# Rotary K/Q chain moved earlier: rope copies, low parts and stores, and the Strassen operand sums, reordered on the ACT, DVE, Pool and SP queues

A Trainium2 kernel in raw Bass, reviewed for correctness before it was run.

## The reference

~~~python
import jax, jax.numpy as jnp
from jax import lax
import numpy as np
D_MODEL = 1024
BATCH = 1
SEQ = 1024
DEPTH = 1
MEM_LEN = 256
EPS = 1e-6
CONV_WIDTH = 3
A_WIDTH = D_MODEL // 2
HEAD_DIM = 64
ATTN_WIDTH = D_MODEL // 2
N_Q_HEADS = ATTN_WIDTH // HEAD_DIM
N_KV_HEADS = N_Q_HEADS // 4
KV_WIDTH = N_KV_HEADS * HEAD_DIM
WINDOW = 128
BLOCK = 128
ROPE_THETA = 500000.0
ROT_DIM = HEAD_DIM // 4
MEM_HEADS = 4
MEM_HEAD_DIM = D_MODEL // 8
MEM_WIDTH = MEM_HEADS * MEM_HEAD_DIM
N_BRANCHES = 3
IN_SIZES = (A_WIDTH, A_WIDTH, A_WIDTH, A_WIDTH,
            ATTN_WIDTH, KV_WIDTH, KV_WIDTH, ATTN_WIDTH,
            MEM_WIDTH, MEM_WIDTH,
            N_BRANCHES * D_MODEL)
IN_WIDTH = sum(IN_SIZES)
kernel_name = "hybrid_gated_conv_swa_memxattn_block"
def rms_norm(x, g):
    xf = x.astype(jnp.float32)
    y = xf * lax.rsqrt(jnp.mean(xf * xf, axis=-1, keepdims=True) + EPS)
    return (y * g.astype(jnp.float32)).astype(x.dtype)
def partial_rope(t, pos):
    half = ROT_DIM // 2
    inv_freq = jnp.power(jnp.float32(ROPE_THETA), -jnp.arange(half, dtype=jnp.float32) * (2.0 / ROT_DIM))
    ang = pos.astype(jnp.float32)[:, None] * inv_freq[None, :]
    cos = jnp.cos(ang)[None, :, None, :]
    sin = jnp.sin(ang)[None, :, None, :]
    tr = t[..., :ROT_DIM].astype(jnp.float32)
    t1, t2 = tr[..., :half], tr[..., half:]
    rot = jnp.concatenate([t1 * cos - t2 * sin, t2 * cos + t1 * sin], axis=-1).astype(t.dtype)
    return jnp.concatenate([rot, t[..., ROT_DIM:]], axis=-1)
def short_gated_conv(b, c, u, w_conv):
    s = u.shape[1]
    cu = jnp.pad(c * u, ((0, 0), (1, 1), (0, 0)))
    y = cu[:, :s] * w_conv[0] + cu[:, 1:s + 1] * w_conv[1] + cu[:, 2:] * w_conv[2]
    return b * y
def window_attention_with_sink(q, k, v, sink):
    bsz, s, hq, dh = q.shape
    hkv = k.shape[2]
    grp = hq // hkv
    nb = s // BLOCK
    qb = q.reshape(bsz, nb, BLOCK, hkv, grp, dh)
    pad = ((0, 0), (BLOCK, BLOCK), (0, 0), (0, 0))
    kp = jnp.pad(k, pad).reshape(bsz, nb + 2, BLOCK, hkv, dh)
    vp = jnp.pad(v, pad).reshape(bsz, nb + 2, BLOCK, hkv, dh)
    kw = jnp.concatenate([kp[:, :nb], kp[:, 1:nb + 1], kp[:, 2:]], axis=2)
    vw = jnp.concatenate([vp[:, :nb], vp[:, 1:nb + 1], vp[:, 2:]], axis=2)
    qpos = jnp.arange(nb)[:, None] * BLOCK + jnp.arange(BLOCK)[None, :]
    kpos = (jnp.arange(nb)[:, None] - 1) * BLOCK + jnp.arange(3 * BLOCK)[None, :]
    valid = ((jnp.abs(qpos[:, :, None] - kpos[:, None, :]) <= WINDOW)
             & (kpos >= 0)[:, None, :] & (kpos < s)[:, None, :])
    scores = jnp.einsum('bnqhgd,bnkhd->bnhgqk', qb, kw,
                        preferred_element_type=jnp.float32) * (dh ** -0.5)
    scores = jnp.where(valid[None, :, None, None], scores, -jnp.inf)
    sink_l = sink.astype(jnp.float32).reshape(hkv, grp)[None, None, :, :, None, None]
    m = jnp.maximum(jnp.max(scores, axis=-1, keepdims=True), sink_l)
    p = jnp.exp(scores - m)
    p = p / (jnp.sum(p, axis=-1, keepdims=True) + jnp.exp(sink_l - m))
    out = jnp.einsum('bnhgqk,bnkhd->bnqhgd', p.astype(v.dtype), vw)
    return out.reshape(bsz, s, hq * dh)
def memory_cross_attention(q, mk, mv):
    dm = q.shape[-1]
    scores = jnp.einsum('bshd,bmhd->bhsm', q, mk,
                        preferred_element_type=jnp.float32) * (dm ** -0.5)
    p = jax.nn.softmax(scores, axis=-1)
    out = jnp.einsum('bhsm,bmhd->bshd', p.astype(mv.dtype), mv)
    return out.reshape(q.shape[0], q.shape[1], -1)
def hybrid_layer(x, mem, g_pre, w_in, w_conv, attn_sink, g_mem, w_mem_kv,
                 w_up_a, w_up_b, w_up_m, w_out, g_post):
    bsz, s, d = x.shape
    h = rms_norm(x, g_pre)
    proj = h @ w_in
    idx = list(np.cumsum(IN_SIZES)[:-1])
    (a_b, a_c, a_x, a_z, b_q, b_k, b_v, b_z, m_q, m_z, gate_logits) = jnp.split(proj, idx, axis=-1)
    ya = short_gated_conv(a_b, a_c, a_x, w_conv) * jax.nn.silu(a_z)
    ua = ya @ w_up_a
    pos = jnp.arange(s)
    q = partial_rope(b_q.reshape(bsz, s, N_Q_HEADS, HEAD_DIM), pos)
    k = partial_rope(b_k.reshape(bsz, s, N_KV_HEADS, HEAD_DIM), pos)
    v = b_v.reshape(bsz, s, N_KV_HEADS, HEAD_DIM)
    yb = window_attention_with_sink(q, k, v, attn_sink) * jax.nn.silu(b_z)
    ub = yb @ w_up_b
    mn = rms_norm(mem, g_mem)
    mkv = mn @ w_mem_kv
    mk, mv = jnp.split(mkv, 2, axis=-1)
    mlen = mem.shape[1]
    ym = memory_cross_attention(m_q.reshape(bsz, s, MEM_HEADS, MEM_HEAD_DIM),
                                mk.reshape(bsz, mlen, MEM_HEADS, MEM_HEAD_DIM),
                                mv.reshape(bsz, mlen, MEM_HEADS, MEM_HEAD_DIM)) * jax.nn.silu(m_z)
    um = ym @ w_up_m
    gates = jax.nn.sigmoid(gate_logits.astype(jnp.float32)).astype(x.dtype).reshape(bsz, s, N_BRANCHES, d)
    merged = gates[:, :, 0] * ua + gates[:, :, 1] * ub + gates[:, :, 2] * um
    out = merged @ w_out
    return x + rms_norm(out, g_post)
def setup_inputs(seed: int = 0) -> dict:
    key = jax.random.key(seed)
    ks = jax.random.split(key, 14)
    f32 = jnp.float32
    nrm = lambda k, shape, fan_in: jax.random.normal(k, shape, f32) * (fan_in ** -0.5)
    gain = lambda k, shape: 1.0 + 0.05 * jax.random.normal(k, shape, f32)
    return {
        "x": jax.random.normal(ks[0], (BATCH, SEQ, D_MODEL), f32),
        "mem": jax.random.normal(ks[1], (BATCH, MEM_LEN, D_MODEL), f32),
        "g_pre": gain(ks[2], (DEPTH, D_MODEL)),
        "w_in": nrm(ks[3], (DEPTH, D_MODEL, IN_WIDTH), D_MODEL),
        "w_conv": nrm(ks[4], (DEPTH, CONV_WIDTH, A_WIDTH), CONV_WIDTH),
        "attn_sink": 0.5 * jax.random.normal(ks[5], (DEPTH, N_Q_HEADS), f32),
        "g_mem": gain(ks[6], (DEPTH, D_MODEL)),
        "w_mem_kv": nrm(ks[7], (DEPTH, D_MODEL, 2 * MEM_WIDTH), D_MODEL),
        "w_up_a": nrm(ks[8], (DEPTH, A_WIDTH, D_MODEL), A_WIDTH),
        "w_up_b": nrm(ks[9], (DEPTH, ATTN_WIDTH, D_MODEL), ATTN_WIDTH),
        "w_up_m": nrm(ks[10], (DEPTH, MEM_WIDTH, D_MODEL), MEM_WIDTH),
        "w_out": nrm(ks[11], (DEPTH, D_MODEL, D_MODEL), D_MODEL),
        "g_post": gain(ks[12], (DEPTH, D_MODEL)),
    }
def reference(x, mem, g_pre, w_in, w_conv, attn_sink, g_mem, w_mem_kv,
              w_up_a, w_up_b, w_up_m, w_out, g_post):
    for l in range(DEPTH):
        x = hybrid_layer(x, mem, g_pre[l], w_in[l], w_conv[l], attn_sink[l], g_mem[l],
                         w_mem_kv[l], w_up_a[l], w_up_b[l], w_up_m[l], w_out[l], g_post[l])
    return x
_drawn_inputs = setup_inputs
def setup_inputs(seed=0):
    import zlib
    import numpy as np
    out = dict(_drawn_inputs(seed))
    spreads = {}
    factors = {'attn_sink': 64.0, 'g_mem': 8.0, 'w_up_b': 5.012}
    for name, (base, spread) in spreads.items():
        noise = np.random.default_rng([zlib.crc32(name.encode()), seed]).standard_normal(out[name].shape)
        drawn = base * np.exp(spread * noise) if base else spread * noise
        out[name] = __import__('jax').numpy.asarray(drawn.astype(out[name].dtype))
    for name, factor in factors.items():
        out[name] = (out[name] * factor).astype(out[name].dtype)
    return out
~~~

## The kernel before

This version passed the check below.

Parts that the change does not touch are left out, as marked.

~~~python
from contextlib import ExitStack
import numpy as np
import concourse.bass as bass
from concourse import mybir
P = 128
D = 1024
SEQ = 1024
KC = D // P
NB = SEQ // P
HALF = 512
AW = D // 2
AC = AW // P
HEAD = 64
GROUP = 4
HEADS = 8
MEM = 256
MHEADS = 4
WIN = 3 * P
EPS = 1e-6
ROPE_THETA = 500000.0
ROT = HEAD // 4
BANKS = (2, 0, 1)
HC = KC // 2
F32 = mybir.dt.float32
F32R = mybir.dt.float32r
ALU = mybir.AluOpType
ACT = mybir.ActivationFunctionType
AX = mybir.AxisListType
T_K, T_V, T_Q, T_CONV, T_GA, T_ZB, T_MQ, T_GB, T_ZM, T_GM = 0, 1, 2, 6, 22, 30, 34, 38, 46, 50
GATE = (T_GA, T_GB, T_GM)
TILES = [(T_K, T_Q), (T_Q + 1, T_Q + 2), (T_Q + 3, T_V)]
# ... lines 32 to 35 left out
PAIRS = len(TILES)
P_DIRECT, P_SPILL, P_ATT, P_CONV = 3, 3, 4, PAIRS - 2 * AC
SILU = (3, 4, 3 + AC // 2 + KC, 4 + AC // 2 + KC)
P_LAST = PAIRS - 1
ATT_GROUPS = 2 * NB
M_STEPS = 16
B11, T3, T2, T4, B21, T1, B22 = range(7)
H_OF = {"P1": B11, "P2": B21, "P3": B22, "P4": T4, "P5": T1, "P6": T2, "P7": T3}
A11, A12, A21, A22, S1, S2, S4 = range(7)
W_OF = {"P1": A11, "P2": A12, "P3": S4, "P4": A22, "P5": S1, "P6": S2, "P7": A21}
S_NTH = {"P5": 1, "P7": 2, "P6": 3, "P3": 4}
B12 = T1
DIRECT = ("A11", "A12", "A21", "A22")
# ... lines 49 to 57 left out
ORDER = slot_order()
AT = {slot: n for n, slot in enumerate(ORDER)}
NS = len(ORDER)
N_DIRECT = 4 * P_DIRECT
PRODUCTS = [slot for slot in ORDER[N_DIRECT:] if slot[0] != "m"]
BANK_AT = {slot: n for n, slot in enumerate(PRODUCTS)}
SPLITS = (T3, T2, T4, T1)
RING = 4
UPS = 3 * KC
AREA = 14400
X0, B11F, B21F, B12F, B22F, T3F = 0, 8192, 10240, 12288, 0, 2048
COS0, SIN0, SWAP0, QHI0, VR0, VP0 = 4096, 5120, 6144, 0, 12288, 12288
ROTATED = (7168, 2048, 7168, 2048, 3072)
SWAPS = (SWAP0, SWAP0, SWAP0, VP0 + SEQ, SWAP0)
# ... lines 72 to 78 left out
YA_ORDER = (2, 0, 1, 3)
# ... lines 80 to 87 left out
H_BLOCKS = [(idx, j, at + j * HALF) for idx, at in ((B11, B11F), (B21, B21F), (B12, B12F), (B22, B22F))
            for j in range(HC)]
SUM_AT = {T1: B11F, T3: T3F, T2: B12F, T4: B21F}
ROPES = [(0, None), (1, 0), (2, 1), (3, 2), (4, 3)]
V_TILE = 5
TILE_SLOTS = (3, 4, 6, 8, 10, 12)
SWAP_ROWS = [(r + ROT // 2) % ROT if r < ROT else r for r in range(HEAD // 2)]
# ... lines 95 to 106 left out
def hybrid_layer(nc, x, mem, w8, wup, wmem, wout, g_pre, g_mem, g_post, w_conv, sink,
                 cos, sin, mask, ident_in, out):
    ctx = ExitStack()
    with ctx:
        def sb(name, shape, dt=F32):
            return ctx.enter_context(nc.sbuf_tensor(name, shape, dt))
        def psum(name, shape):
            return ctx.enter_context(nc.psum_tensor(name, shape, F32))
        def sem(name):
            return ctx.enter_context(nc.semaphore(name))
        def dram(name, shape):
            return nc.dram_tensor(name, shape, F32, kind="Internal").ap()
        def two_names(name, shape):
            with nc.sbuf_tensor(name, shape, F32) as as_f32:
# ... lines 121 to 228 left out
        sb_landed, yb_made, sm_landed = sem("sb_landed"), sem("yb_made"), sem("sm_landed")
        sum_made = {T3: sem("t3_made"), T2: sem("t2_made"), T4: sem("t4_made"), T1: sem("t1_made")}
        s_made, hi_made, lo_made, slot_done = sem("s_made"), sem("hi_made"), sem("lo_made"), sem("slot_done")
        a_made, b_made, c_made, d_made = sem("a_made"), sem("b_made"), sem("c_made"), sem("d_made")
# ... lines 233 to 266 left out
        def operand(n):
            if n >= NS:
                return spots[:, (n - NS) % 4, :]
            p, name = ORDER[n]
            if p == "m":
# ... lines 272 to 277 left out
        def wait_operand(eng, n):
            if n >= NS:
                g = n - NS
                eng.wait_ge(spot_landed[g % 4], 16 * (PAIRS + g // 4 + 1))
                return
# ... lines 283 to 291 left out
        def _(sp):
            def load_spot(j, p):
# ... lines 294 to 303 left out
                sp.dma_start(spots[:, j, :], src).then_inc(spot_landed[j], 16)
            def store_rope(j):
                c = ROPES[j][1]
                high, low, done = rope_high_at[j].bitcast(F32), rope_low_at[j].bitcast(F32), rope_stored[j]
                sp.wait_ge(rope_lo, j + 1)
                for g in range(2):
                    own, other = slice(g * HEAD, (g + 1) * HEAD), slice((1 - g) * HEAD, (2 - g) * HEAD)
                    if c is None:
                        sp.dma_start(kh_d[own, g, :], high[own, :]).then_inc(done, 16)
                        sp.dma_start(kh_d[other, g, :], high[own, :]).then_inc(done, 16)
                        sp.dma_start(kl_d[own, g, :], low[own, :]).then_inc(done, 16)
                    else:
                        sp.dma_start(q_d[:, own, g, c, :].rearrange("b p q -> p b q"),
                                     high[own, :].rearrange("p (b q) -> p b q", b=NB)).then_inc(done, 16)
                        sp.dma_start(q_d[:, other, g, c, :].rearrange("b p q -> p b q"),
                                     low[own, :].rearrange("p (b q) -> p b q", b=NB)).then_inc(done, 16)
            for b in range(4):
                sp.dma_start(f32(X0 + b * D, D), x[b * P:(b + 1) * P, :]).then_inc(x_landed[b], 16)
            sp.dma_start(ident[:, :], ident_in).then_inc(ident_landed, 16)
            sp.dma_start(gpre[:, :], g_pre).then_inc(ident_landed, 16)
            load_spot(A11, 0)
            load_spot(A21, 0)
            for b in range(4, NB):
                sp.dma_start(f32(X0 + b * D, D), x[b * P:(b + 1) * P, :]).then_inc(x_landed[b], 16)
            load_spot(A12, 0)
            load_spot(A22, 0)
            for dst, src in ((gmem[:, :], g_mem), (wconv[:, :, :], w_conv), (sinkb[:, :], sink), (maskb[:, :], mask)):
                sp.dma_start(dst, src).then_inc(small_landed, 16)
            for j in (A11, A21, A12, A22):
                load_spot(j, 1)
            for g in range(2):
                for part in range(2):
                    row = (1 - g) * HEAD + part * HEAD // 2
                    sp.dma_start(kl_d[row:row + HEAD // 2, g, :], sin[ROT:ROT + HEAD // 2, :]).then_inc(zero_stored, 16)
            sp.wait_ge(x_turned, 2 * KC)
            sp.dma_start(cosb, cos).then_inc(rope_landed, 16)
            sp.dma_start(sinb, sin).then_inc(rope_landed, 16)
            for j in range(4):
                load_spot(j, 2)
            load_spot(A11, 3)
            load_spot(A12, 3)
            store_rope(0)
            load_spot(A21, 3)
            load_spot(A22, 3)
            store_rope(1)
            def store_raw(p, side, half, made):
                if p in SILU:
                    sp.wait_ge(silu_made, silu_block(p, {(0, 0): 0, (1, 0): 1, (1, 1): 2, (0, 1): 3}[side, half]) + 1)
                else:
                    sp.wait_ge(made, p - P_DIRECT + 1)
                sp.dma_start(raw_d[TILES[p][side] - T_GA][:, half * HALF:(half + 1) * HALF],
                             raw_block(side, half)).then_inc(raw_stored[2 * side + half], 16)
            def load_block(i):
                first = min(max(i - 1, 0), NB - 3) * P
                if i == 0:
                    for j in range(len(ROPES) - 1):
                        wait_stored(sp, j)
                    sp.wait_ge(zero_stored, 16 * 4)
                    sp.dma_start(q_stack_f32[:, :, 0:GROUP - 1, :], q_d[0][:, :, 0:GROUP - 1, :]).then_inc(q_landed, 16)
                else:
                    sp.wait_ge(scored, 8 * i)
                    sp.dma_start(q_stack_f32, q_d[i]).then_inc(q_landed, 16)
                sp.dma_start(kwin_hi_f32, kh_d[:, :, first:first + WIN]).then_inc(kh_landed, 16)
                sp.dma_start(kwin_lo_f32, kl_d[:, :, first:first + WIN]).then_inc(kl_landed, 16)
            def last_queries():
                j = len(ROPES) - 1
                high, low = rope_high_at[j].bitcast(F32), rope_low_at[j].bitcast(F32)
                wait_stored(sp, 2)
                sp.wait_ge(rope_lo, j + 1)
                for g in range(2):
                    own, other = slice(g * HEAD, (g + 1) * HEAD), slice((1 - g) * HEAD, (2 - g) * HEAD)
                    sp.dma_start(q_stack_f32[own, g, GROUP - 1, :], high[own, 0:P]).then_inc(q_landed, 16)
                    sp.dma_start(q_stack_f32[other, g, GROUP - 1, :], low[own, 0:P]).then_inc(q_landed, 16)
            def load_sb(i):
                if i == 0:
                    for j in range(4):
                        sp.wait_ge(raw_stored[j], 16 * 2)
                else:
# ... lines 382 to 418 left out
                if not P_SPILL <= p < P_CONV:
                    return
                late = p in SILU
                if step == ("P5" if late else "P2"):
                    store_raw(p, 0, 0, c11)
                elif step == ("next P2" if late else "P4"):
                    store_raw(p, 1, 0, c21)
                elif step == ("next P6" if late else "P5"):
                    store_raw(p, 1, 1, c22)
                elif step == ("next P7" if late else "P3"):
                    store_raw(p, 0, 1, c12)
            def load_gate(g):
                if g == 0:
                    sp.wait_ge(mscored, 2 * NB)
                elif g == 1:
                    sp.wait_ge(mpv_done, NB)
                elif g - 2 < KC:
                    sp.wait_ge(up_taken, g - 1)
                else:
                    sp.wait_ge(merged_done, g - 1 - KC)
                sp.dma_start(gate_of(g), raw_d[GATE[g // KC] + g % KC - T_GA]).then_inc(gate_landed[g % 2], 16)
            for p, name in ORDER[N_DIRECT:]:
                if p == "m":
                    if name + 4 < M_STEPS:
                        load_m(name + 4)
                    if name == M_STEPS - 1:
                        load_mq(0)
                        load_sm(0)
                    continue
                gr, i = p - P_ATT, p - P_CONV
                if name == "P1":
                    load_spot(A11, p + 1)
                    if p == P_DIRECT:
                        store_rope(2)
                    if p == P_ATT + ATT_GROUPS:
                        for n in range(4):
                            load_m(n)
                elif name == "P2":
                    load_spot(A12, p + 1)
                    load_spot(A21, p + 1)
                    store_block(p - 1, "next P2")
                    if 1 <= gr <= ATT_GROUPS and gr % 2 == 0:
                        store_attention(gr // 2 - 1)
                    if p > P_CONV:
                        store_cross(i - 1)
                        load_sm(i)
                elif name == "P6":
                    load_spot(A22, p + 1)
                    store_block(p - 1, "next P6")
                    if p == P_DIRECT:
                        store_rope(3)
                    if 0 <= gr < ATT_GROUPS - 1 and gr % 2 == 1:
                        load_block((gr + 1) // 2)
                    if gr == ATT_GROUPS - 1:
                        sp.wait_ge(scored, 4 * ATT_GROUPS)
                        for b in range(2):
                            sp.dma_start(memx[:, b, :], mem[b * P:(b + 1) * P, :]).then_inc(mem_landed, 16)
                elif name == "P7":
                    store_block(p - 1, "next P7")
                elif name == "P4":
                    if p == P_DIRECT:
                        last_queries()
                        load_block(0)
                        store_rope(4)
                    if p == P_LAST:
                        load_gate(0)
                elif name == "P5":
                    if 1 <= gr < ATT_GROUPS and gr % 2 == 1:
                        load_sb(gr // 2)
                    if P_CONV <= p < P_LAST:
                        load_mq(p + 1 - P_CONV)
                store_block(p, name)
            store_cross(NB - 1)
            sp.wait_ge(ob_stored, 16 * NB)
            def load_y(n):
                which, c = divmod(n, AC)
                if n >= 4:
                    sp.wait_ge(y_lo_made, n - 3)
                else:
                    sp.wait_ge(ya_made, AC)
                    sp.wait_ge(mpv_done, NB)
                if n == AC:
                    sp.wait_ge(om_stored, 16 * NB)
                sp.dma_start(y_block(n), (ob_d, om_d)[which][c]).then_inc(y_landed[n % 4], 16)
            def load_wo(n):
                if n >= 3:
                    sp.wait_ge(wo_lo_made, n - 2)
                else:
                    sp.wait_ge(lo_made, NS)
                nh, k = divmod(n, KC)
                sp.dma_start(spots[:, 4 + n % 3, :], wout[nh][:, k * HALF:(k + 1) * HALF]).then_inc(wo_landed[n % 3], 16)
            load_gate(1)
            for g in range(UPS):
                if g >= 2:
                    load_gate(g)
                if g + 4 < UPS:
                    sp.wait_ge(lo_made, NS + g + 1)
                    sp.dma_start(spots[:, g % 4, :], wup[g + 4]).then_inc(spot_landed[g % 4], 16)
                if g < 8:
# ... lines 518 to 541 left out
        def _(pool):
            def low_part(n):
                pool.wait_ge(hi_made, n + 1)
                nc.gpsimd.tensor_tensor(ring[:, n % RING, 1, :], operand(n), ring[:, n % RING, 0, :].bitcast(F32),
                                        ALU.subtract).then_inc(lo_made, 1)
            def low_of_h(n):
                idx, j, place = H_BLOCKS[n]
                if n < KC:
                    pool.wait_ge(h_copied, n + 1)
                else:
                    pool.wait_ge(h_copied_act, n - KC + 1)
                pool.wait_ge(h_hi_made, n + 1)
                nc.gpsimd.tensor_tensor(hc[:, idx, 1, j, :], f32(place, HALF), hc[:, idx, 0, j, :].bitcast(F32),
                                        ALU.subtract).then_inc(h_lo_pool, 1)
            def low_of_combination(idx, j):
                nth = SPLITS.index(idx)
                pool.wait_ge(comb_hi, HC * nth + j + 1)
                nc.gpsimd.tensor_tensor(hc[:, idx, 1, j, :], f32(SUM_AT[idx] + j * HALF, HALF),
                                        hc[:, idx, 0, j, :].bitcast(F32), ALU.subtract).then_inc(comb_pool, 1)
            def rope_low(j):
                pool.wait_ge(rope_hi, j + 1)
                nc.gpsimd.tensor_tensor(rope_low_at[j], rotated(j), rope_high_at[j].bitcast(F32),
                                        ALU.subtract).then_inc(rope_lo, 1)
            pool.wait_ge(xs_made, 2)
            low_part(0)
            low_part(1)
            low_of_h(2)
            low_part(2)
            low_part(3)
            for n in range(4, 2 * KC, 2):
                low_of_h(n)
            low_part(4)
            low_part(5)
            low_part(6)
            low_part(7)
            low_part(8)
            low_part(9)
            rope_low(0)
            low_part(10)
            rope_low(1)
            low_part(11)
            low_part(12)
            low_part(13)
            for j in (0, 2):
                low_of_combination(T1, j)
            low_part(14)
            rope_low(2)
            low_part(15)
            low_part(16)
            low_part(17)
            low_part(18)
            rope_low(3)
            low_part(19)
            rope_low(4)
            for n in range(20, NS + 3):
                low_part(n)
            for g in range(UPS):
                if g + 3 < UPS:
                    low_part(NS + g + 3)
                n = y_step(g)
                if n is not None:
                    which, c = divmod(n, AC)
                    pool.wait_ge(y_hi_made, n + 1)
                    nc.gpsimd.tensor_tensor(y_of[1 + which][:, c, 1, :], y_block(n), y_of[1 + which][:, c, 0, :].bitcast(F32),
                                            ALU.subtract).then_inc(y_lo_made, 1)
        @block.tensor
        def _(pe):
            def product(n, moving_hi, moving_lo, bank):
                r = n % RING
                pe.wait_ge(hi_made, n + 1)
                pe.wait_ge(lo_made, n + 1)
                for k in range(HC):
                    hi, lo = ring[:, r, 0, k * P:(k + 1) * P], ring[:, r, 1, k * P:(k + 1) * P]
                    pe.matmul(bank, hi, moving_hi(k), start=(k == 0), stop=False)
                    pe.matmul(bank, hi, moving_lo(k), start=False, stop=False)
                    mm = pe.matmul(bank, lo, moving_hi(k), start=False, stop=(k == HC - 1))
                return mm
            def direct(p, name, half, k, bank, first, last):
                r = AT[(p, name)] % RING
                row = {"1": 0, "2": 1}[name[2]]
                idx = ((B11, B21), (B12, B22))[half][row]
                hi, lo = ring[:, r, 0, k * P:(k + 1) * P], ring[:, r, 1, k * P:(k + 1) * P]
                dst = bank[:, half * HALF:(half + 1) * HALF]
                pe.matmul(dst, hi, hc[:, idx, 0, k, :], start=first, stop=False)
                pe.matmul(dst, hi, hc[:, idx, 1, k, :], start=False, stop=False)
                if p == 0 and half == 0 and k == 0:
                    pe.wait_ge(lo_made, AT[(p, name)] + 1)
                return pe.matmul(dst, lo, hc[:, idx, 0, k, :], start=False, stop=last)
# ... lines 630 to 851 left out
            def up(g, chunks, half_major, begin, end):
                n, br, bank = NS + g, g // KC, tile_bank(g)
                r, y = (NS + g) % RING, y_of[g // KC]
                pe.wait_ge(hi_made, n + 1)
                pe.wait_ge(lo_made, n + 1)
# ... lines 857 to 922 left out
        def _(act):
# ... lines 924 to 945 left out
            def copy_h(n):
                nc.scalar.activation(f32(H_BLOCKS[n][2], HALF), spare[n % 4], ACT.Identity,
                                     scale=gpre[:, n % KC:n % KC + 1]).then_inc(h_copied_act, 1)
            def high_of_combination(idx):
                if idx == T1:
                    wait_slot(act, 2, "A21")
# ... lines 952 to 965 left out
            for n in range(2 * KC):
                high_of_h(n)
                if n >= KC:
                    copy_h(n)
                if n == 1:
                    square_sum(5)
                if n == 2:
                    high_part(2)
                    high_part(3)
                if n == 3:
                    square_sum(6)
                if n == 4:
                    roots(2)
                    square_sum(7)
                if n == 6:
                    roots(3)
                    act.wait_ge(inv_made, 1)
                    for b in range(6, NB):
                        ins = nc.scalar.activation(f32(X0 + b * D, D), f32(X0 + b * D, D), ACT.Copy,
                                                   scale=st[:, 9, b:b + 1])
                    ins.then_inc(xs_act, 1)
                if n == 2 * KC - 2:
                    high_part(4)
                    high_part(5)
            def rope_high(j):
                act.wait_ge(roped, j + 1)
                if j == 0:
                    act.wait_ge(comb_hi, 2 * HC)
                nc.scalar.activation(rope_high_at[j], rotated(j), ACT.Copy).then_inc(rope_hi, 1)
            high_part(6)
            high_part(7)
            act.wait_ge(ssq_made, NB)
            high_of_combination(T3)
            high_part(8)
            high_of_combination(T2)
            high_part(9)
            rope_high(0)
            high_part(10)
            rope_high(1)
            high_part(11)
            high_of_combination(T4)
            high_part(12)
            high_part(13)
            high_of_combination(T1)
            high_part(14)
            rope_high(2)
            high_part(15)
            wait_slot(act, 2, "A22")
            act.wait_ge(comb_dve, 2 * HC)
            nc.scalar.copy(v_raw, tile_bank(V_TILE)).then_inc(v_copied, 1)
            def block_sigmoid(p, nth, made):
                n = silu_block(p, nth)
                act.wait_ge(made, p - P_DIRECT + 1)
                at_least(act, silu_made, n - 1)
                if n == 0:
                    act.wait_ge(comb_pool, 2)
                    act.wait_ge(comb_dve, 3 * HC + 2)
                side, half = ((0, 0), (1, 0), (1, 1), (0, 1))[nth]
                nc.scalar.activation(sig_block(n), raw_block(side, half), ACT.Sigmoid).then_inc(sig_made, 1)
            def side(gr):
                g = gr % 2
                own, other = slice(g * HEAD, (g + 1) * HEAD), slice((1 - g) * HEAD, (2 - g) * HEAD)
                act.wait_ge(pv_done, gr + 1)
                at_least(act, o_taken, gr)
                nc.scalar.copy(o_side[own, :], pv[other, :]).then_inc(o_sided, 1)
            def exps(gr):
                act.wait_ge(nm_ready, gr + 1)
                nc.scalar.activation(st[:, 4, 4:8], st[:, 4, 0:4], ACT.Exp)
                for h in range(GROUP):
                    ins = nc.scalar.activation(probs[:, h, :], probs[:, h, :], ACT.Exp,
                                               bias=st[:, 3, h:h + 1], accum_out=st[:, 5, h:h + 1])
                ins.then_inc(exped, 1)
            def normalise(gr):
                act.wait_ge(inverse_made, gr + 1)
                for h in range(GROUP):
                    ins = nc.scalar.activation(probs[:, h, :], probs[:, h, :], ACT.Copy, scale=st[:, 6, h:h + 1])
                ins.then_inc(p_ready, 1)
            def take_probs(gr):
                at_least(act, pv_done, gr)
                for j, bank in enumerate(BANKS):
                    act.wait_ge(turned, 3 * gr + j + 1)
                    nc.scalar.activation(pt_hi[:, j, :], sa[:, bank, :], ACT.Copy).then_inc(pt_hi_made, 1)
            def mem_squares():
                act.wait_ge(mem_landed, 32)
# ... lines 1050 to 1068 left out
                at_least(act, ya_made, c)
                nc.scalar.activation(conv_sig, raw_tile(1), ACT.Sigmoid).then_inc(cz_sig, 1)
            def ya_high(nth):
                c = YA_ORDER[nth]
                act.wait_ge(ya_made, c + 1)
                src = f32(YA0 + c * SEQ, SEQ) if c < 2 else conv_t
                nc.scalar.activation(y_of[0][:, nth, 0, :], src, ACT.Copy).then_inc(ya_hi_made, 1)
            for n, (p, name) in list(enumerate(ORDER))[N_DIRECT:]:
                if name == "P1":
                    take_a(p)
                high_part(n + RING)
                if p == "m":
                    if name < 8 and name % 2 == 1:
                        act.wait_ge(slot_done, n + 1)
                        nc.scalar.activation(mk_hi[:, name // 2, :], sa[:, (name // 2) % 3, 0:MEM],
                                             ACT.Copy).then_inc(mk_hi_made, 1)
                    if name == M_STEPS - 1:
                        act.wait_ge(slot_done, n + 1)
                        nc.scalar.copy(mv[:, 0, :], sa[:, 2, :])
                        nc.scalar.copy(mv[:, 1, :], pv[:, :]).then_inc(mv_made, 1)
                    continue
                gr, i = p - P_ATT, p - P_CONV
                if name == "P1":
                    if 1 <= gr <= ATT_GROUPS:
                        side(gr - 1)
                    if p - 1 in SILU:
                        block_sigmoid(p - 1, 2, c22)
                    if 2 <= i and i % 2 == 0:
                        conv_sigmoid(i // 2 - 1)
                    if p == P_LAST:
                        ya_high(0)
                        ya_high(1)
                elif name == "P2":
                    if p - 1 in SILU:
                        block_sigmoid(p - 1, 3, c12)
                elif name == "P6":
                    if p == P_DIRECT:
                        rope_high(3)
                    if 0 <= gr < ATT_GROUPS:
                        exps(gr)
                    if 0 <= i:
                        cross_exps(i)
                elif name == "P7":
                    if p == P_DIRECT:
                        rope_high(4)
                    if 0 <= gr < ATT_GROUPS:
                        normalise(gr)
                    if p in SILU:
                        block_sigmoid(p, 0, c11)
                    if p == P_LAST:
                        ya_high(2)
                elif name == "P4":
                    if p == P_CONV - 2:
                        mem_squares()
                elif name == "P5":
                    if 0 <= gr < ATT_GROUPS:
                        take_probs(gr)
                    if 0 <= i:
                        cross_take(i)
                    if p == P_CONV - 2:
                        act.wait_ge(mem_var, 1)
                        nc.scalar.activation(st[:, 2, 0:2], st[:, 8, 0:2], ACT.Sqrt).then_inc(mem_root, 1)
                elif name == "P3":
                    if p in SILU:
                        block_sigmoid(p, 1, c21)
            conv_sigmoid(AC - 1)
            ya_high(3)
            def gate_sigmoid(g):
                act.wait_ge(gate_landed[g % 2], 16 * (g // 2 + 1))
                nc.scalar.activation(gate_of(g), gate_of(g), ACT.Sigmoid).then_inc(gate_sig, 1)
            def y_high(n):
                which, c = divmod(n, AC)
                act.wait_ge(y_landed[n % 4], 16 * (n // 4 + 1))
                if n == AC:
                    act.wait_ge(slot_done, NS + KC)
                nc.scalar.activation(y_of[1 + which][:, c, 0, :], y_block(n), ACT.Copy).then_inc(y_hi_made, 1)
            def wo_high(n):
                nh, k = divmod(n, KC)
                if n == KC:
                    act.wait_ge(slot_done, NS + 2 * KC)
                act.wait_ge(wo_landed[n % 3], 16 * (n // 3 + 1))
                nc.scalar.activation(wo_of[nh][:, k, 0, :], spots[:, 4 + n % 3, :], ACT.Copy).then_inc(wo_hi_made, 1)
# ... lines 1151 to 1154 left out
            for g in range(UPS):
                gate_sigmoid(g)
                if g >= 1 and g + 3 < UPS:
                    high_part(NS + g + 3)
                if y_step(g) is not None:
                    y_high(y_step(g))
# ... lines 1161 to 1187 left out
        def _(dve):
# ... lines 1189 to 1214 left out
            def copy_h(n):
# ... lines 1216 to 1225 left out
                if n < KC:
                    nc.vector.tensor_scalar(f32(place, HALF), spare[n % 4], g, None, ALU.mult).then_inc(h_copied, 1)
            def sum_t1(j):
                b11, b12 = f32(B11F + j * HALF, HALF), f32(B12F + j * HALF, HALF)
                dve.wait_ge(h_copied, j + 1)
                dve.wait_ge(h_copied_act, j + 1)
                dve.wait_ge(h_lo_pool, h_lo_count(HC, h_lo_pool))
                nc.vector.tensor_tensor(b11, b12, b11, ALU.subtract).then_inc(sum_made[T1], 1)
            def sum_t3(j):
                b22, b12 = f32(B22F + j * HALF, HALF), f32(B12F + j * HALF, HALF)
                dve.wait_ge(h_copied_act, HC + j + 1)
                nc.vector.tensor_tensor(f32(T3F + j * HALF, HALF), b22, b12, ALU.subtract).then_inc(sum_made[T3], 1)
            def sum_t2(j):
                b22, t1 = f32(B22F + j * HALF, HALF), f32(B11F + j * HALF, HALF)
                dve.wait_ge(sum_made[T1], j + 1)
# ... lines 1241 to 1244 left out
            def sum_t4(j):
                b21, t2 = f32(B21F + j * HALF, HALF), f32(B12F + j * HALF, HALF)
                dve.wait_ge(sum_made[T2], j + 1)
                nc.vector.tensor_tensor(b21, b21, t2, ALU.subtract).then_inc(sum_made[T4], 1)
            def low_of_combination(idx):
                for j in (1, 3) if idx == T1 else range(HC):
# ... lines 1251 to 1318 left out
                nc.vector.tensor_tensor(part, part, sig_block(n), ALU.mult).then_inc(silu_made, 1)
            def swap_rows(j):
                t = ROPES[j][0]
                dve.wait_ge(slot_done, TILE_SLOTS[t])
                if j == 3:
                    dve.wait_ge(comb_hi, 2 * HC)
                    dve.wait_ge(comb_dve, 2 * HC)
                else:
                    at_least(dve, roped, min(j, 3))
                nc.vector.stream_shuffle(swap(j), tile_bank(t), SWAP_ROWS).then_inc(swapped, 1)
            def times_cos(j):
                t = ROPES[j][0]
                dve.wait_ge(rope_landed, 32)
                if 2 <= j < 4:
                    wait_stored(dve, j - 2)
                if j == 1:
                    dve.wait_ge(comb_dve, HC)
                nc.vector.tensor_tensor(rotated(j), tile_bank(t), cosb, ALU.mult).then_inc(cos_made, 1)
            def rotate(j):
                dve.wait_ge(swapped, j + 1)
                link(nc.vector.tensor_tensor(swap(j), swap(j), sinb, ALU.mult))
                dve.wait_ge(cos_made, j + 1)
                nc.vector.tensor_tensor(rotated(j), rotated(j), swap(j), ALU.add).then_inc(roped, 1)
            nc.vector.memset(st[:, :, :], 0.0).then_inc(st_cleared, 1)
            dve.wait_ge(st_cleared, 1)
            scale_pair(0)
            scale_pair(1)
            for n in range(2 * KC):
                copy_h(n)
                if n == 3:
                    scale_pair(2)
                if n == 5:
                    scale_pair(3)
                if n >= KC + HC:
                    j = n - KC - HC
                    sum_t1(j)
                    sum_t3(j)
                    sum_t2(j)
            swap_rows(0)
            times_cos(0)
            rotate(0)
            low_of_combination(T3)
            swap_rows(1)
            times_cos(1)
            rotate(1)
            swap_rows(2)
            times_cos(2)
            for j in range(HC):
                sum_t4(j)
            low_of_combination(T2)
            low_of_combination(T4)
            swap_rows(3)
            times_cos(3)
            sums_first(P_DIRECT)
            sum_s2(P_DIRECT)
            rotate(2)
            swap_rows(4)
            times_cos(4)
            sum_s4(P_DIRECT)
            low_of_combination(T1)
            rotate(3)
            rotate(4)
            dve.wait_ge(small_landed, 64)
            def make_values():
                cols = [slice(g * HEAD, (g + 1) * HEAD) for g in range(2)]
                dve.wait_ge(comb_pool, 2)
                dve.wait_ge(v_turned, 2)
                for half in range(2):
                    bank = (sa[:, 2, :], pv[:, :])[half].rearrange("p (b d) -> p b d", b=4)
                    blocks = slice(4 * half, 4 * half + 4)
                    for g in range(2):
                        ins = nc.vector.tensor_copy(v_pair[:, blocks, g, cols[g]], bank[:, :, cols[g]])
                    link(ins)
                    for g in range(2):
                        ins = nc.vector.tensor_tensor(v_pair[:, blocks, g, cols[1 - g]], bank[:, :, cols[g]],
                                                      v_pair[:, blocks, g, cols[g]].bitcast(F32), ALU.subtract)
                    ins.then_inc(v_made, 1)
            def softmax_head(gr):
                i, g = divmod(gr, 2)
                if gr == 0:
                    wait_stored(dve, len(ROPES) - 1)
                mask_at = {0: 2 * P, NB - 1: 0}.get(i, P)
                for h in range(GROUP):
                    dve.wait_ge(scored, GROUP * gr + h + 1)
                    nc.vector.memset(st[:, 11, GROUP * g + h:GROUP * g + h + 1], 0.0)
                    nc.vector.tensor_tensor_reduce(
                        out=probs[:, h, :], in0=score_bank(h), in1=maskb[:, mask_at:mask_at + WIN],
                        scale=float(HEAD) ** -0.5, scalar=-3.0e38, op0=ALU.add, op1=ALU.max,
                        accum_out=st[:, 0, h:h + 1]).then_inc(masked, 1)
                dve.wait_ge(masked, GROUP * gr + GROUP)
                sinks = sinkb[:, GROUP * g:GROUP * g + GROUP]
                link(nc.vector.tensor_tensor(st[:, 1, 0:4], st[:, 0, 0:4], sinks, ALU.max))
                link(nc.vector.tensor_scalar(st[:, 3, 0:4], st[:, 1, 0:4], -1.0, None, ALU.mult))
                nc.vector.tensor_tensor(st[:, 4, 0:4], sinks, st[:, 3, 0:4], ALU.add).then_inc(nm_ready, 1)
# ... lines 1413 to 1610 left out
            def gate_up(g):
                br, k = divmod(g, KC)
                dve.wait_ge(slot_done, NS + g + 1)
                dve.wait_ge(gate_sig, g + 1)
                bank, gated = tile_bank(g), gate_of(g)
# ... lines 1616 to 1624 left out
            def last_gate_up(half):
# ... lines 1626 to 1632 left out
                else:
                    dve.wait_ge(slot_done, NS + UPS)
                    nc.vector.tensor_tensor(gated, gated, bank, ALU.mult).then_inc(up_taken, 1)
                    dve.wait_ge(up_taken, UPS)
# ... lines 1637 to 1699 left out
def kernel(x, mem, g_pre, w_in, w_conv, attn_sink, g_mem, w_mem_kv, w_up_a, w_up_b, w_up_m, w_out, g_post):
# ... lines 1701 to 1733 left out
    ins = [nc.dram_tensor(f"in_{n}", a.shape, F32, kind="ExternalInput").ap() for n, a in arrays.items()]
    out = nc.dram_tensor("out_0", (SEQ, D), F32, kind="ExternalOutput").ap()
# ... lines 1736 to 1739 left out
~~~

## The change

The change brings the rotary stage forward so that the first attention block's keys and queries reach DRAM and come back sooner. ACT makes each rope high part earlier, Pool follows with the low part, and SP stores each tile one place earlier and issues `last_queries()` and `load_block(0)` at P6 instead of P4. On DVE the `sum_t1` and `sum_t3` sums run one trip behind the h copies, all `sum_t2` sums follow the loop, and `rotate(3)` moves ahead of the last T1 low parts. The arithmetic and buffer placement are unchanged.

~~~diff
--- before.py
+++ after.py
@@ -339,14 +339,15 @@
             sp.dma_start(cosb, cos).then_inc(rope_landed, 16)
             sp.dma_start(sinb, sin).then_inc(rope_landed, 16)
             for j in range(4):
                 load_spot(j, 2)
+            store_rope(0)
             load_spot(A11, 3)
             load_spot(A12, 3)
-            store_rope(0)
+            store_rope(1)
             load_spot(A21, 3)
             load_spot(A22, 3)
-            store_rope(1)
+            store_rope(2)
             def store_raw(p, side, half, made):
                 if p in SILU:
                     sp.wait_ge(silu_made, silu_block(p, {(0, 0): 0, (1, 0): 1, (1, 1): 2, (0, 1): 3}[side, half]) + 1)
                 else:
@@ -448,9 +449,9 @@
                 gr, i = p - P_ATT, p - P_CONV
                 if name == "P1":
                     load_spot(A11, p + 1)
                     if p == P_DIRECT:
-                        store_rope(2)
+                        store_rope(3)
                     if p == P_ATT + ATT_GROUPS:
                         for n in range(4):
                             load_m(n)
                 elif name == "P2":
@@ -465,9 +466,11 @@
                 elif name == "P6":
                     load_spot(A22, p + 1)
                     store_block(p - 1, "next P6")
                     if p == P_DIRECT:
-                        store_rope(3)
+                        last_queries()
+                        load_block(0)
+                        store_rope(4)
                     if 0 <= gr < ATT_GROUPS - 1 and gr % 2 == 1:
                         load_block((gr + 1) // 2)
                     if gr == ATT_GROUPS - 1:
                         sp.wait_ge(scored, 4 * ATT_GROUPS)
@@ -475,12 +478,8 @@
                             sp.dma_start(memx[:, b, :], mem[b * P:(b + 1) * P, :]).then_inc(mem_landed, 16)
                 elif name == "P7":
                     store_block(p - 1, "next P7")
                 elif name == "P4":
-                    if p == P_DIRECT:
-                        last_queries()
-                        load_block(0)
-                        store_rope(4)
                     if p == P_LAST:
                         load_gate(0)
                 elif name == "P5":
                     if 1 <= gr < ATT_GROUPS and gr % 2 == 1:
@@ -573,28 +572,24 @@
             low_part(4)
             low_part(5)
             low_part(6)
             low_part(7)
+            rope_low(0)
             low_part(8)
             low_part(9)
-            rope_low(0)
-            low_part(10)
             rope_low(1)
-            low_part(11)
-            low_part(12)
-            low_part(13)
+            for n in range(10, 14):
+                low_part(n)
+            rope_low(2)
             for j in (0, 2):
                 low_of_combination(T1, j)
             low_part(14)
-            rope_low(2)
             low_part(15)
+            rope_low(3)
             low_part(16)
             low_part(17)
-            low_part(18)
-            rope_low(3)
-            low_part(19)
             rope_low(4)
-            for n in range(20, NS + 3):
+            for n in range(18, NS + 3):
                 low_part(n)
             for g in range(UPS):
                 if g + 3 < UPS:
                     low_part(NS + g + 3)
@@ -995,25 +990,26 @@
             high_part(6)
             high_part(7)
             act.wait_ge(ssq_made, NB)
             high_of_combination(T3)
+            rope_high(0)
             high_part(8)
             high_of_combination(T2)
             high_part(9)
-            rope_high(0)
+            rope_high(1)
             high_part(10)
-            rope_high(1)
+            high_of_combination(T4)
             high_part(11)
-            high_of_combination(T4)
             high_part(12)
             high_part(13)
+            rope_high(2)
             high_of_combination(T1)
             high_part(14)
-            rope_high(2)
             high_part(15)
             wait_slot(act, 2, "A22")
             act.wait_ge(comb_dve, 2 * HC)
             nc.scalar.copy(v_raw, tile_bank(V_TILE)).then_inc(v_copied, 1)
+            rope_high(3)
             def block_sigmoid(p, nth, made):
                 n = silu_block(p, nth)
                 act.wait_ge(made, p - P_DIRECT + 1)
                 at_least(act, silu_made, n - 1)
@@ -1098,20 +1094,18 @@
                     if p == P_LAST:
                         ya_high(0)
                         ya_high(1)
                 elif name == "P2":
+                    if p == P_DIRECT:
+                        rope_high(4)
                     if p - 1 in SILU:
                         block_sigmoid(p - 1, 3, c12)
                 elif name == "P6":
-                    if p == P_DIRECT:
-                        rope_high(3)
                     if 0 <= gr < ATT_GROUPS:
                         exps(gr)
                     if 0 <= i:
                         cross_exps(i)
                 elif name == "P7":
-                    if p == P_DIRECT:
-                        rope_high(4)
                     if 0 <= gr < ATT_GROUPS:
                         normalise(gr)
                     if p in SILU:
                         block_sigmoid(p, 0, c11)
@@ -1348,13 +1342,15 @@
                 if n == 3:
                     scale_pair(2)
                 if n == 5:
                     scale_pair(3)
-                if n >= KC + HC:
-                    j = n - KC - HC
-                    sum_t1(j)
-                    sum_t3(j)
-                    sum_t2(j)
+                if n > KC + HC:
+                    sum_t1(n - KC - HC - 1)
+                    sum_t3(n - KC - HC - 1)
+            sum_t1(HC - 1)
+            sum_t3(HC - 1)
+            for j in range(HC):
+                sum_t2(j)
             swap_rows(0)
             times_cos(0)
             rotate(0)
             low_of_combination(T3)
@@ -1374,10 +1370,10 @@
             rotate(2)
             swap_rows(4)
             times_cos(4)
             sum_s4(P_DIRECT)
+            rotate(3)
             low_of_combination(T1)
-            rotate(3)
             rotate(4)
             dve.wait_ge(small_landed, 64)
             def make_values():
                 cols = [slice(g * HEAD, (g + 1) * HEAD) for g in range(2)]
~~~

## The check

The check is the build for the chip, then a run in the instruction-level simulator with its race detector on. The run must end, and the outputs must be finite and agree with the reference within bounds. The ways it can end:

A. it passes
B. a data race: two accesses to the same memory (SBUF, PSUM or DRAM) that nothing orders, a PSUM bank conflict among them
C. a semaphore race: a wait that different increments can meet, or an increment or clear that is not ordered with a wait and can change what the wait sees
D. deadlock or hang: instructions wait on each other for ever, whether the build finds the cycle, the simulator stops, or the run times out
E. NaN or inf turns up in an output or on the way
F. wrong values: finite, but they differ from the reference by more than the check allows
G. a read of memory that was never written or still holds another tile's data, or an access out of bounds
H. the build refuses the kernel: no space, an operand or instruction that the hardware rules do not allow, or a check of the builder such as low-precision accumulation
I. the chip stops the program with an error

## The review, before the run

The change only reorders instructions on four in-order queues. The main risk is therefore a wait whose increment now sits behind it, and after that an aliased buffer written earlier than before.

**ACT, the rope and combination order (least trust).** The new sequence is `high_of_combination(T3)`, `rope_high(0)`, `high_part(8)`, `high_of_combination(T2)`. The diff does not touch `rope_high`:
- `act.wait_ge(roped, j + 1)`
- `if j == 0: act.wait_ge(comb_hi, 2 * HC)`

With `HC = KC // 2 = 4`, the second wait needs `comb_hi >= 8`.

The body that increments `comb_hi` is left out, but its consumers fix the count.
- Pool waits `comb_hi, HC * nth + j + 1` with `nth = SPLITS.index(idx)` and `SPLITS = (T3, T2, T4, T1)`. That means four increments per combination, in ACT's own order.
- `swap_rows(3)` waits `comb_hi, 2 * HC` before writing at `VP0 + SEQ`, which is 13312. That lies inside the T2 sums (12288 to 14336), so eight means that T3 and T2 are both done.

Before the change, T3 and T2 both preceded `rope_high(0)`, so the count was 8 and the wait passed. Now only T3 precedes it, so the count is 4. The four missing increments come from `high_of_combination(T2)`, which is later on the same queue. ACT waits on itself.

The rest of the machine then stops.
- `rope_hi` stays 0, so Pool stops at `rope_low(0)` after `low_part(7)`.
- SP stops at `store_rope(0)`, which waits `rope_lo >= 1`.
- DVE can finish T3's low parts, `rotate(1)` and `swap_rows(2)`. It then stops in `times_cos(2)` at `wait_stored(dve, 0)`.
- PE lacks `hi_made >= 9`, because `high_part(8)` is behind the blocked wait.

No other engine plausibly supplies the increments. DVE and Pool signal `comb_dve` and `comb_pool`, and both wait on `comb_hi`.

The wait probably protects the destination of `rope_high_at[0]`, whose address is not shown, against readers up to the T2 stage. `roped >= 1` already follows every `sum_t2` in DVE order, so the wait may be stricter than the data needs. It is still emitted.

**DVE sums.** `sum_t1(j)` and `sum_t3(j)` now run at n = 13, 14, 15 for j = 0, 1, 2, and j = 3 follows the loop. Each index runs once. The waits `h_copied_act, j + 1` and `HC + j + 1` are met by ACT's copy loop, which does not wait on these sums. `sum_t2` moves later and still follows the T1 and T3 that read `b12`. All of these sums precede `swap_rows(0)`. Safe.

**Rotated buffers.** `rotated` repeats 7168 for tiles 0 and 2, and 2048 for tiles 1 and 3. `times_cos(2)` and `times_cos(3)` still wait for stores 0 and 1. `times_cos(1)` overwrites T3 only after `comb_dve >= HC`. Unchanged.

**SP order, ignoring the stall.** `store_rope(1)` needs `low_part(9)`, which uses operands loaded earlier. `store_rope(2)` needs `rotate(2)`, behind `sums_first(P_DIRECT)`. The pair-3 spots it uses are loaded before that store. No second cycle was found there.

**Pool and ACT pairing.** Pool keeps every low part from 0 to NS + 2 once: 10 to 13 by loop, 14 to 17 singly, then `range(18, NS + 3)`. Rope low parts stay in order 0 to 4. `rope_high(3)` follows `high_part(15)` and `rope_high(4)` follows `high_part(17)`, which matches Pool.

**Block 0 loads.** `last_queries()` waits `rope_lo >= 5`. `load_block(0)` still waits for all four earlier stores and `zero_stored`. The move from P4 to P6 is consistent.

**Shapes, dtypes, numerics.** No operand, address, PSUM bank or operation changes.

A race report before the stall is unlikely, because the moved writes up to that point run later than before or keep their waits. The stall comes during the direct products, before any output is written.

Chances: A 2%, B 3%, C 1%, D 91%, E 0.5%, F 1%, G 0.5%, H 0.5%, I 0.5%.

Forecast: D

## The result

The version deadlocked.

~~~text
DeadlockException: Deadlock detected!
simulate(): machine quiescent with 30 timeline(s) still parked — deadlock:
  core 0 I-1805: parked on SemWait { wait: SyncWait { sync_type: semaphore, id: 153, ant_name: Some("hi_made"), wait_mode: sem_ge_imm, wait_value: Some(9), wait_reg: None }, receive_overhead_ns: 12 }
  core 0 I-7029: parked on SemWait { wait: SyncWait { sync_type: semaphore, id: 134, ant_name: Some("comb_hi"), wait_mode: sem_ge_imm, wait_value: Some(8), wait_reg: None }, receive_overhead_ns: 8 }
  core 0 I-7031: parked on DeviceAcquire { device: Engine { engine: Activation, component: WAIT_STAGE }, role: OTHER, parts: DeviceParts { mask: 65535, mode: 0 } }
  core 0 I-8612: parked on SemWait { wait: SyncWait { sync_type: semaphore, id: 119, ant_name: Some("rope_stored0"), wait_mode: sem_ge_imm, wait_value: Some(96), wait_reg: None }, receive_overhead_ns: 7 }
  core 0 I-8614: parked on DeviceAcquire { device: Engine { engine: DVE, component: WAIT_STAGE }, role: OTHER, parts: DeviceParts { mask: 65535, mode: 0 } }
  core 0 I-8616: parked on DeviceAcquire { device: Engine { engine: DVE, component: WAIT_STAGE }, role: OTHER, parts: DeviceParts { mask: 65535, mode: 0 } }
  core 0 I-8618: parked on DeviceAcquire { device: Engine { engine: DVE, component: WAIT_STAGE }, role: OTHER, parts: DeviceParts { mask: 65535, mode: 0 } }
  core 0 I-8620: parked on DeviceAcquire { device: Engine { engine: DVE, component: WAIT_STAGE }, role: OTHER, parts: DeviceParts { mask: 65535, mode: 0 } }
  core 0 I-8622: parked on DeviceAcquire { device: Engine { engine: DVE, component: WAIT_STAGE }, role: OTHER, parts: DeviceParts { mask: 65535, mode: 0 } }
  core 0 I-8624: parked on DeviceAcquire { device: Engine { engine: DVE, component: WAIT_STAGE }, role: OTHER, parts: DeviceParts { mask: 65535, mode: 0 } }
  core 0 I-8626: parked on DeviceAcquire { device: Engine { engine: DVE, component: WAIT_STAGE }, role: OTHER, parts: DeviceParts { mask: 65535, mode: 0 } }
  core 0 I-8628: parked on DeviceAcquire { device: Engine { engine: DVE, component: WAIT_STAGE }, role: OTHER, parts: DeviceParts { mask: 65535, mode: 0 } }
  core 0 I-8636: parked on DeviceAcquire { device: Engine { engine: DVE, component: ISSUE_QUEUE }, role: OTHER, parts: DeviceParts { mask: 65535, mode: 0 } }
  core 0 I-94: parked on SemWait { wait: SyncWait { sync_type: semaphore, id: 118, ant_name: Some("rope_lo"), wait_mode: sem_ge_imm, wait_value: Some(1), wait_reg: None }, receive_overhead_ns: 0 }
  core 0 I-962: parked on SemWait { w
~~~

## The repair

A later version passed the same check. Against the failing version:

~~~diff
--- before.py
+++ after.py
@@ -979,19 +979,20 @@
                         ins = nc.scalar.activation(f32(X0 + b * D, D), f32(X0 + b * D, D), ACT.Copy,
                                                    scale=st[:, 9, b:b + 1])
                     ins.then_inc(xs_act, 1)
                 if n == 2 * KC - 2:
                     high_part(4)
                     high_part(5)
             def rope_high(j):
                 act.wait_ge(roped, j + 1)
                 if j == 0:
-                    act.wait_ge(comb_hi, 2 * HC)
+                    act.wait_ge(sum_made[T2], HC)
+                    act.wait_ge(h_lo_pool, h_lo_count(2 * KC - 1, h_lo_pool))
                 nc.scalar.activation(rope_high_at[j], rotated(j), ACT.Copy).then_inc(rope_hi, 1)
             high_part(6)
             high_part(7)
             act.wait_ge(ssq_made, NB)
             high_of_combination(T3)
             rope_high(0)
             high_part(8)
             high_of_combination(T2)
             high_part(9)
~~~

## Why

**The lines at fault.** The change places `rope_high(0)` directly after `high_of_combination(T3)` on ACT. It leaves the body of `rope_high` as it was, including:

`if j == 0:`
`act.wait_ge(comb_hi, 2 * HC)`

`HC` is `KC // 2`, and `KC` is 8, so the wait asks for 8. The increments of `comb_hi` are in lines left out. Its consumers fix the rate: Pool waits `comb_hi, HC * nth + j + 1` with `SPLITS = (T3, T2, T4, T1)`, so each combination gives four, T3 first and T2 second.

**Waiter and holder in code order.** Both are on ACT's queue.

- Before the change: `high_of_combination(T3)`, `high_part(8)`, `high_of_combination(T2)`, `high_part(9)`, `rope_high(0)`. The instructions ahead of the wait bring the count to 8.
- After the change: `high_of_combination(T3)`, `rope_high(0)`, `high_part(8)`, `high_of_combination(T2)`. The instructions ahead of the wait bring the count to 4.

The waiter stands in front. The holder of the four missing increments, `high_of_combination(T2)`, stands behind it on the same in-order queue. ACT waits for its own later instruction.

**How the message follows.** The tool shows a wait on `comb_hi` parked at value 8, and another instruction parked at the Activation wait stage. The other named waits are consequences.

- `rope_lo` at 1 is the wait in `store_rope(0)` on SP. Pool cannot supply it, because `rope_low(0)` needs `rope_hi >= 1`.
- `rope_stored0` at 96 fits `wait_stored(dve, 0)` in `times_cos(2)`. `store_rope(0)` issues three DMAs for each of two `g`, and 6 × 16 = 96. The DVE instructions behind it are parked in its wait stage and issue queue.
- `hi_made` at 9 needs `high_part(8)`, which stands behind the blocked ACT wait. PE is the likely waiter, since Pool stops at `rope_low(0)` before `low_part(8)`. The tool line does not name the engine.

**The repair.** It keeps the new order and replaces the `comb_hi` wait by two others:

`act.wait_ge(sum_made[T2], HC)`
`act.wait_ge(h_lo_pool, h_lo_count(2 * KC - 1, h_lo_pool))`

Neither depends on ACT work behind `rope_high(0)`. `sum_made[T2]` comes from the DVE sums, which run before `swap_rows(0)` and `rotate(0)`. By its name and its use around `low_of_h`, `h_lo_pool` counts Pool's low parts of h. Those stand before `rope_low(0)` in Pool's order and take their inputs from the copy loops already past. The cycle is gone.

This is a cure, not a silencing of the check. The repaired version passed with the race detector on, so `rope_high(0)` did not need T2's high parts to be made first. The old wait asked for a later event than the data required.

The printed hunk is the whole difference from the failing version. The SP moves, the Pool order, the delayed `sum_t1`, `sum_t3` and `sum_t2`, the earlier `rotate(3)`, and `load_block(0)` at P6 all stayed and passed, so none of them is part of the fault. Moving `rope_high(0)` back behind `high_of_combination(T2)` would also break this cycle (not run).

**Not settled.** The address of `rope_high_at[0]` and the body of `h_lo_count` are not shown. Which readers each new wait guards is therefore an inference, as is whether both are needed. The tool text is cut off, so Pool's own wait is not visible.

## On a chip

The chip would hang too: the Trainium skill's PSUM page ("PSUM — Partial Sum Buffer") gives ScalarE a strict FIFO queue, so nothing behind the blocked instruction can raise `comb_hi`. The page "Debugging Trainium Hangs" lists unsatisfiable semaphore waits as a cause of kernel hangs, reported as an execution timeout. No chip run is shown.

## The review in hindsight

The review was right, and for the reason the run shows. The deciding step was to open the unchanged body of `rope_high` and count `comb_hi` at its new place: "Now only T3 precedes it, so the count is 4." It recovered the four increments per combination from Pool's wait, although the incrementing lines are left out. It also predicted the secondary stalls at `store_rope(0)`, `times_cos(2)` and `hi_made >= 9`, all of which the tool lists.

One remark was narrower than the repair. The review said `roped >= 1` already follows every `sum_t2` and that the wait "may be stricter than the data needs." The wait was too strict, as the repaired run shows. The review did not say what should replace it, and it did not consider Pool's low parts of h, which the repair orders through `h_lo_pool`. Whether dropping the `comb_hi` wait alone would have raced is not run.

## What to carry to other kernels

When a call moves forward on an in-order queue, open its body and recount every semaphore it waits on at the new position, counting only increments that come from instructions ahead of it, or from other engines whose own waits do not lead back to an instruction behind it. A wait that was met simply because its producer stood earlier on the same queue becomes a self-deadlock once the two swap places. Such a wait may also stand in for an earlier event. Here it was replaced by waits on the DVE sums and Pool's `h_lo_pool` count, which kept the earlier position and passed with the race detector on.
